# A change to a kernel

A Trainium2 kernel in raw Bass. Each change is traced through the code before it is run; then its result is given, and at the end why.

## The inputs

From the reference program:

~~~python
D_MODEL = 1024
BATCH = 1
SEQ = 512
DEPTH = 2
CHUNK = 64
N_META = 16
HEAD_DIM = 64
N_Q_HEADS = D_MODEL // HEAD_DIM
N_KV_HEADS = N_Q_HEADS // 4
GROUP = N_Q_HEADS // N_KV_HEADS
WINDOW = 128
WINDOW_CHUNKS = WINDOW // CHUNK
CONV_CH = D_MODEL
CONV_K = 31
D_FF = ((8 * D_MODEL // 3 + 127) // 128) * 128
Q_W = N_Q_HEADS * HEAD_DIM
KV_W = N_KV_HEADS * HEAD_DIM
P_IN = 2 * CONV_CH + Q_W + 2 * KV_W + 2 * D_MODEL
EPS = 1e-6
NEG = -1e30
kernel_name = "hybrid_conformer_swa_sink_meta"
_drawn_inputs = setup_inputs
def setup_inputs(seed: int = 0) -> dict:
    key = jax.random.key(seed)
    ks = jax.random.split(key, 24)
    nrm = lambda k, shape, s: jax.random.normal(k, shape, jnp.float32) * s
    gain = lambda k, shape: 1.0 + nrm(k, shape, 0.05)
    return {
        "x": nrm(ks[0], (BATCH, SEQ, D_MODEL), 1.0),
        "meta_tokens": nrm(ks[1], (N_META, D_MODEL), 1.0),
        "ffn1_norm": gain(ks[2], (DEPTH, D_MODEL)),
        "ffn1_w_in": nrm(ks[3], (DEPTH, D_MODEL, 2 * D_FF), D_MODEL ** -0.5),
        "ffn1_w_out": nrm(ks[4], (DEPTH, D_FF, D_MODEL), D_FF ** -0.5),
        "mix_norm": gain(ks[5], (DEPTH, D_MODEL)),
        "w_in": nrm(ks[6], (DEPTH, D_MODEL, P_IN), D_MODEL ** -0.5),
        "gate_bias": nrm(ks[7], (DEPTH, 2 * D_MODEL), 0.02),
        "conv_w": nrm(ks[8], (DEPTH, CONV_K, CONV_CH), CONV_K ** -0.5),
        "conv_b": nrm(ks[9], (DEPTH, CONV_CH), 0.02),
        "conv_ln_g": gain(ks[10], (DEPTH, CONV_CH)),
        "conv_ln_b": nrm(ks[11], (DEPTH, CONV_CH), 0.02),
        "conv_w_out": nrm(ks[12], (DEPTH, CONV_CH, D_MODEL), CONV_CH ** -0.5),
        "q_norm": gain(ks[13], (DEPTH, HEAD_DIM)),
        "k_norm": gain(ks[14], (DEPTH, HEAD_DIM)),
        "attn_sinks": nrm(ks[15], (DEPTH, N_Q_HEADS), 0.5),
        "attn_w_out": nrm(ks[16], (DEPTH, Q_W, D_MODEL), Q_W ** -0.5),
        "w_out": nrm(ks[17], (DEPTH, D_MODEL, D_MODEL), D_MODEL ** -0.5),
        "ffn2_norm": gain(ks[18], (DEPTH, D_MODEL)),
        "ffn2_w_in": nrm(ks[19], (DEPTH, D_MODEL, 2 * D_FF), D_MODEL ** -0.5),
        "ffn2_w_out": nrm(ks[20], (DEPTH, D_FF, D_MODEL), D_FF ** -0.5),
    }
def setup_inputs(seed=0):
    import zlib
    import numpy as np
    out = dict(_drawn_inputs(seed))
    spreads = {}
    factors = {'gate_bias': 8.0,
     'conv_b': 3.191,
     'conv_ln_b': 6.589,
     'q_norm': 8.0,
     'k_norm': 8.0,
     'attn_sinks': 8.0}
    for name, (base, spread) in spreads.items():
        noise = np.random.default_rng([zlib.crc32(name.encode()), seed]).standard_normal(out[name].shape)
        drawn = base * np.exp(spread * noise) if base else spread * noise
        out[name] = __import__('jax').numpy.asarray(drawn.astype(out[name].dtype))
    for name, factor in factors.items():
        out[name] = (out[name] * factor).astype(out[name].dtype)
    return out
~~~

## The kernel

This version passes the check below. Parts that the changes do not touch are left out, as marked.

~~~python
from contextlib import ExitStack
import concourse.bass as bass
from concourse import mybir
F32, F32R = mybir.dt.float32, mybir.dt.float32r
ACT = mybir.ActivationFunctionType
ALU = mybir.AluOpType
AX = mybir.AxisListType
P = 128
DEPTH, D, SEQ, META = 2, 1024, 512, 16
CHUNK, HD, CONV_K = 64, 64, 31
FF = 2816
NT = META + SEQ
NH = NT // 2
LAST = DEPTH - 1
KD, KF = D // P, FF // P
CHUNKS = ((0, 7), (7, 14), (14, KF))
STAGES = 2 * DEPTH
KP = KD // 2
# ... lines 19 to 31 left out
ROWS = R_CW + CONV_K
TB_GATE, TB_CONV = R_GA * DEPTH, R_CW * DEPTH
A, B, GA, GB = "a", "b", "ga", "gb"
# ... lines 35 to 53 left out
U_A, U_S12, U_S43, U_A22 = (0, 8), (2, 10), (4, 12), (6, 7)
BASE_UNITS, MORE_UNITS = 8, 6
T1, T3, T2, T4, B21, B22, B11 = range(7)
PRODUCT = {"P1": (U_A, 0, B11), "P2": (U_A, 1, B21), "P3": (U_S43, 0, B22), "P4": (U_A22, 0, T4),
# ... lines 58 to 107 left out
REGION = regions()
# ... lines 109 to 129 left out
def freed(j, part):
    s, c, i = chunk_of(j)
    product = {"A": "P2", "S12": "P6", "S43": "P7", "A22": "P4"}[part]
# ... lines 133 to 137 left out
    if after_mixer:
        m = {"A": 6, "S12": 7, "S43": 5, "A22": 4}[part]
        return USED["mix", s // 2, B_MO + m] if i or part == "A22" else 0
    if i == 0:
        return USED[product, j - 1]
    if part == "A22":
        return USED[product, j - 3]
    s, c, _ = chunk_of(j - 2)
    return USED["out", s, c, {"A": 6, "S12": 7, "S43": 5}[part]]
# ... lines 147 to 150 left out
def mix_freed(l, n):
# ... lines 152 to 155 left out
    if REGION[(2 * l + 1) * KF - 1] == 0:
# ... lines 157 to 169 left out
def build(nc, x, params, qk_gain, sinks, pairs, outs7, outs8, mixes, out):
    rows = lambda w: w.rearrange("l (k p) n -> p l k n", p=P)
    ctx = ExitStack()
    with ctx:
        def sb(name, shape, dt=F32, at=ctx):
            return at.enter_context(nc.sbuf_tensor(name, shape, dt))
        def sem(name):
            return ctx.enter_context(nc.semaphore(name))
        resid = sb("resid", [P, KD, NT])
        shared = ExitStack()
        x7h, x7l = sb("x7h", [P, KP, 7 * NH], F32R, shared), sb("x7l", [P, KP, 7 * NH], F32R, shared)
        tmp = sb("tmp", [P, 8 * NH], at=shared)
# ... lines 182 to 184 left out
        wha = sb("wha", [P, BASE_UNITS, KP, P], F32R)
        whole = ExitStack()
        wfa = sb("wfa", [P, BASE_UNITS, KP, P], at=whole)
        whole.close()
        wla = sb("wla", [P, BASE_UNITS, KP, P], F32R)
# ... lines 190 to 193 left out
        prm = sb("prm", [P, KD, DEPTH * ROWS])
        lp = sb("lp", [P, KD, ROWS])
        gnext = sb("gnext", [P, KD])
        qk = sb("qk", [HD, 4])
        gkq = sb("gkq", [HD, DEPTH])
        lgkq = sb("lgkq", [HD, 1])
        sink = sb("sink", [P, DEPTH, GROUPS, 2])
# ... lines 201 to 208 left out
        whb = sb("whb", [P, MORE_UNITS, KP, P], F32R, ffn)
        whole = ExitStack()
        wfb = sb("wfb", [P, MORE_UNITS, KP, P], at=whole)
        whole.close()
        wlb = sb("wlb", [P, MORE_UNITS, KP, P], F32R, ffn)
        raw = sb("raw", [P, 2, 4 * KP, P], at=ffn)
# ... lines 215 to 226 left out
        sb("spare", [P, (MORE_UNITS * 2 * KP * P + 8 * KP * P) - (KD * NT + U_SLOTS * (CONV_K - 1 + NT)
                         + 2 * (PAD + NT) + 2 * NT + NCH * HD + 4 * P)], at=mix)
        gates_at = ExitStack()
        ga, gb = sb("ga", [P, KD, NT], at=gates_at), sb("gb", [P, KD, NT], at=gates_at)
# ... lines 231 to 234 left out
        acc_m, sq_m = pflat[:, 0:NT], pflat[:, NT:3 * NT].rearrange("p (s n) -> p s n", s=2)
# ... lines 236 to 266 left out
        def units(bufs, u, n):
            t, u = (bufs[0], u) if u < BASE_UNITS else (bufs[1], u - BASE_UNITS)
            return t[:, u:u + n, :, :].rearrange("p u k c -> p (u k) c")
        hi_units, lo_units, f32_units = (wha, whb), (wla, wlb), (wfa, wfb)
        def of_pair(j):
            post = j // KF == STAGES - 1
            return first(post), half(post)
        def x_bank(j):
            _, c, i = chunk_of(j)
            n = CHUNKS[c][1] - CHUNKS[c][0]
            return (ptr, po[:, 2, :], po[:, 3, :])[(n - 1 - i) % 3][:, 0:of_pair(j)[1]]
        def y_bank(j):
            return pov[:, 0:of_pair(j)[1]]
        def z_bank(j):
            return po[:, 0, 0:of_pair(j)[1]]
# ... lines 282 to 287 stand in the diff
            last = s * KF + CHUNKS[c][1] - 1
            return (s * len(CHUNKS) + c) * KD + m + 1, OUT_UNITS[1 - REGION[last]][m % 3], CHUNKS[c][1] - CHUNKS[c][0]
        def out_load(s, c, m):
            return (s * len(CHUNKS) + c) * (3 if m % 3 < 2 else 2) + m // 3 + 1
        def mix_units(bufs, n):
            return units(bufs, MIX_UNITS[n % 4], 2)
        def mix_turn(l, n):
            return n % 4, (l * NBLK + n) // 4 + 1
        def x7_stage(s):
            return s
        def two(ap):
            return ap.rearrange("p (h n) -> p h n", h=2)
        def two1(ap):
            return ap.rearrange("p k (h n) -> p (k h) n", h=2)
# ... lines 302 to 307 stand in the diff
        ob_in, ob_hi, ob_lo = [sem(f"ob_in{s}") for s in range(3)], sem("ob_hi"), sem("ob_lo")
        b_done, t_step, x7_hi, x7_lo = sem("b_done"), sem("t_step"), sem("x7_hi"), sem("x7_lo")
        e1_done, e5_done, e6_done = sem("e1_done"), sem("e5_done"), sem("e6_done")
        c11_taken, c12_taken = sem("c11_taken"), sem("c12_taken")
        c22_taken, c21_taken = sem("c22_taken"), sem("c21_taken")
        gate_done, h_done = sem("gate_done"), sem("h_done")
        ffn_taken, res_done = sem("ffn_taken"), sem("res_done")
        blk_used = sem("blk_used")
        out_taken = sem("out_taken")
        x_in = [sem(f"x_in{k}") for k in range(KD)]
        par_in = sem("par_in")
        const_done, halves_done = sem("const_done"), sem("halves_done")
        gkq_done = sem("gkq_done")
        x_hi, x_sq, x_lo = sem("x_hi"), sem("x_sq"), sem("x_lo")
        acc_done = sem("acc_done")
# ... lines 323 to 353 left out
                return l * GROUPS * NPOS + g * (NPOS - 1) + pos - 1
            return (l * GROUPS + g) * NPOS + pos
        def o_from(l, b):
            return tok0(max(b * SB, lead(l)))
        def short(l, g, i):
            return l == LAST and (i < 2 or i > 2 and FILL[g][i - 3][0] in (GA, GB))
        @block.sync
        def _(sp):
            def load_x(k):
                sp.dma_start(resid[:, k, :], x[:, k, :]).then_inc(x_in[k], 16)
            def load_pair(j):
                j0, j1 = run_of(j)
# ... lines 366 to 371 stand in the diff
                sp.dma_start(raw[:, j % 2, 0:KP, :], pairs[j, :, 0:KP, :]).then_inc(raw22_in[j % 2], 16)
            def load_out(s, c, m):
                count, u, k = out_block(s, c, m)
                sp.wait_ge(blk_used, out_freed(s, c, m))
                n = count - 1 - (s * len(CHUNKS) + c) * KD
                i = s * len(CHUNKS) + c
                src = outs8[s * KD + n, :, :, :] if k == KD else outs7[(i - s) * KD + n, :, :, :]
                sp.dma_start(units(f32_units, u, 2)[:, 0:k, :], src).then_inc(ob_in[m % 3], 16)
            def stage(s):
                for c, (ta, tb) in enumerate(CHUNKS):
                    for t in range(ta, tb):
                        j = s * KF + t
                        if j + 2 < run_of(j)[1]:
                            load_pair(j + 2)
                        if t == tb - 2:
                            load_out(s, c, 0)
                        if t == tb - 1:
                            load_out(s, c, 1)
# ... lines 390 to 397 stand in the diff
                stage(2 * l)
                for g in range(GROUPS):
                    sp.wait_ge(kn_ready, l * GROUPS + g + 1)
                    sp.dma_start(kn[HD:P, PAD:], kn[0:HD, PAD:]).then_inc(kn_dup, 16)
                sp.wait_ge(blk_used, USED["mix", l, B_CONV])
                load_pair((2 * l + 1) * KF)
                load_pair((2 * l + 1) * KF + 1)
                stage(2 * l + 1)
            for m in range(KD):
                sp.wait_ge(res_done, (STAGES * len(CHUNKS) - 1) * KD + m + 1)
                sp.dma_start(out[:, m, :], resid[:, m, META:]).then_inc(fin_out, 16)
            sp.wait_ge(fin_out, 16 * KD)
        @block.gpsimd
        def _(pool):
            nc.gpsimd.memset(eps64[:, :], HD * EPS).then_inc(const_done, 1)
            nc.gpsimd.memset(ident[:, :], 0.0).then_inc(const_done, 1)
            nc.gpsimd.memset(ones[:, :], 1.0).then_inc(const_done, 1)
            nc.gpsimd.memset(eps1[:, :], EPS).then_inc(const_done, 1)
            pool.wait_ge(const_done, 4)
# ... lines 417 to 427 stand in the diff
                pool.wait_ge(blk_used, mix_freed(l, n))
                pool.dma_start(mix_units(hi_units, n), mixes[l * NBLK + n, :, :, :]).then_inc(w_hi[n % 4], 16)
            def mix_lo(l, n):
                pool.wait_ge(w_neg, l * NBLK + n + 1)
                pool.dma_start(mix_units(lo_units, n), mixes[l * NBLK + n, :, :, :], accum_op=ALU.add)\
                    .then_inc(w_lo[n % 4], 16)
            def stage(s):
                for c, (ta, tb) in enumerate(CHUNKS):
                    j0, j1 = s * KF + ta, s * KF + tb
                    more = j1 < run_of(j0)[1]
                    for j in range(j0, j1):
                        if j + 2 < j1:
                            base_lo(j + 2)
                        if j + 1 < j1:
                            base22_lo(j + 1)
                    if more:
# ... lines 444 to 452 stand in the diff
                mix_lo(l, 0)
                mix_hi(l, 1)
                for n in range(2, NBLK):
                    mix_hi(l, n)
                    mix_lo(l, n - 1)
                    if n == B_MO + 5:
                        base_lo((2 * l + 1) * KF)
                mix_lo(l, NBLK - 1)
                base22_lo((2 * l + 1) * KF)
                base_lo((2 * l + 1) * KF + 1)
                stage(2 * l + 1)
# ... lines 464 to 470 stand in the diff
                if n >= NBLK:
                    return
                s, turn = mix_turn(l, n)
                act.wait_ge(w_hi[s], turn * 16)
                func(mix_units(lo_units, n), mix_units(hi_units, n).bitcast(F32), ACT.Copy, scale=-1.0)\
                    .then_inc(w_neg, 1)
            def base_hi(j):
                act.wait_ge(raw_in[j % 2], 16 * (j // 2 + 1))
                if freed(j, "A"):
# ... lines 480 to 485 stand in the diff
                act.wait_ge(raw22_in[j % 2], 16 * (j // 2 + 1))
                if freed(j, "A22"):
# ... lines 488 to 493 stand in the diff
            def sum_hi(j, part):
                act.wait_ge(s_sum, 4 * j + 2 * part + 2)
                u = (U_S12, U_S43)[part][REGION[j]]
                func(units(hi_units, u, 2), units(f32_units, u, 2), ACT.Copy).then_inc(s_hi, 1)
            def out_hi(s, c, m):
                if m >= KD:
                    return
                _, u, k = out_block(s, c, m)
                act.wait_ge(ob_in[m % 3], 16 * out_load(s, c, m))
                func(units(hi_units, u, 2)[:, 0:k, :], units(f32_units, u, 2)[:, 0:k, :], ACT.Copy).then_inc(ob_hi, 1)
            def copy_e1(j):
                act.wait_ge(blk_used, USED["P1", j])
# ... lines 506 to 510 left out
                func(scratch(j)[3], z_bank(j), ACT.Copy).then_inc(e5_done, 1)
            def copy_e6(j):
                act.wait_ge(blk_used, USED["P6", j])
                act.wait_ge(c11_taken, j + 1)
                func(scratch(j)[4], x_bank(j), ACT.Copy).then_inc(e6_done, 1)
            def silu(j):
                act.wait_ge(gate_done, 2 * j + 2)
                act.wait_ge(h_done, j)
                func(scratch(j)[1], scratch(j)[0], ACT.Silu).then_inc(silu_done, 1)
            def inner_hi(j):
                act.wait_ge(h_done, j + 1)
                a, w = of_pair(j)
                func(hh[:, chunk_of(j)[2], a:a + 2 * w], scratch(j)[2], ACT.Copy, scale=-1.0).then_inc(h_hi, 1)
# ... lines 524 to 539 stand in the diff
            def x_parts(l, which, m, s, gain):
                act.wait_ge(acc_done, norm(l, which) * (KD + 2) + m + 1)
                xm = resid[:, m, :]
                func(xh[:, m, :], xm, ACT.Identity, scale=gain).then_inc(x_hi, 1)
                func(sq_m[:, s, :], xm, ACT.Square).then_inc(x_sq, 1)
            def gain_of(row, m):
                if row is None:
                    return gnext[:, bass.ds(m, 1)]
                return lp[:, bass.ds(m, 1), row:row + 1].rearrange("p a b -> p (a b)")
            def std(l, which):
                act.wait_ge(stat_ready, norm(l, which) + 1)
                post = drops(l, which)
                func(cols(t0[:, :], post), bank(pstat, post), ACT.Sqrt, bias=eps1[:, :], scale=1.0 / D)\
                    .then_inc(std_ready, 1)
            def outer(l, m, which, row):
                lw, ww = (l, which) if which < 3 else (l + 1, 0)
                if lw == DEPTH:
# ... lines 557 to 562 left out
            def ffn(l, f):
                s = 2 * l + f
                last_chunk = len(CHUNKS) - 1
                for c, (ta, tb) in enumerate(CHUNKS):
                    j0, j1 = s * KF + ta, s * KF + tb
                    more = j1 < run_of(j0)[1]
                    for j in range(j0, j1):
# ... lines 570 to 574 left out
                        if j + 2 < j1:
                            base_hi(j + 2)
                        elif j + 1 == j1:
                            out_hi(s, c, 0)
                            if more:
                                base_hi(j1)
# ... lines 581 to 588 left out
                        if j + 1 < j1:
                            base22_hi(j + 1)
# ... lines 591 to 595 left out
                    if more:
                        sum_hi(j1, 0)
                        base22_hi(j1)
                        sum_hi(j1, 1)
                    for m in range(KD):
                        if m:
                            out_hi(s, c, m + 2)
                        if m == KD - 1 and more:
                            base_hi(j1 + 1)
                        if c == last_chunk:
                            if f == 0 and m == 0:
                                act.wait_ge(lay, l + 1)
                            if f == 0 and m in (5, 7):
                                neg(l, B_MIX + (m - 5) // 2)
                            act.wait_ge(res_done, out_block(s, c, m)[0])
# ... lines 611 to 628 stand in the diff
                if i == (lead(l) if b == 0 else 0):
                    act.wait_ge(m_ready, (l * GROUPS + g) * NBAT + b + 1)
                for h in range(2):
                    scale, bias = qrms[:, b * SB + i, h:h + 1], negm[:, i, h:h + 1]
                    at = (2 * i + h) * WK
                    func(pw[:, (b + 1) % 2, at:at + WK], score(i, h),
                         ACT.Exp, scale=scale, bias=bias, accum_out=psum[:, i, h:h + 1])
                if i == SB - 1:
                    func(sexp[:, :, :], sdif[:, :, :], ACT.Exp).then_inc(exp_done, 1)
            def take_pt(l, g, pos):
                if pos < lead(l):
                    return
                n = place(l, g, pos)
# ... lines 642 to 661 left out
            def fill_tanh(l, g, i):
# ... lines 663 to 668 left out
                else:
                    buf, row = (ga, R_GA) if kind == GA else (gb, R_GB)
# ... lines 671 to 673 left out
            def square_q(l, g, j):
                act.wait_ge(out_taken, tile(l, T_MIX) + g * GB_N + j + 3)
                a = first(l == LAST)
                func(qsq[:, a:, j], qb[:, a:, j], ACT.Square).then_inc(qsq_ready, 1)
            for l in range(DEPTH):
                ffn(l, 0)
                for g in range(GROUPS):
# ... lines 681 to 699 left out
                    func(t0[0:HD, :], kvp[0:HD, PAD:], ACT.Square).then_inc(ksq_ready, 1)
# ... lines 701 to 743 left out
                for k in range(KD):
                    act.wait_ge(ln_d, l * KD + k + 1)
                    act.wait_ge(ln_acc, l * LN_SUMS + KD - 1 + max(k - 1, 0))
                    func(sq_m[:, k % 2, a:], cv[:, k, a:], ACT.Square).then_inc(ln_sq, 1)
# ... lines 748 to 768 left out
                for m in range(KD):
                    neg(l, B_MO + 3 + m)
                    if m == 1:
                        base_hi(j0)
# ... lines 773 to 776 left out
                    if m == 5:
                        base22_hi(j0)
                    if m == 7:
                        base_hi(j0 + 1)
# ... lines 781 to 784 left out
        def _(pe):
            mm, tr = nc.tensor.matmul, nc.tensor.transpose
            def products(l, n, out_slot, kt, mh_, ml_, begin=True, last=True, before=None, mid=None,
                         k0=0, done=True, post=False):
                s, turn = mix_turn(l, n)
                wh, wl = mix_units(hi_units, n), mix_units(lo_units, n)
# ... lines 791 to 804 left out
            def seventh(name, j, bank, begin=True, ks=range(KP), before=None):
                part, at, operand = PRODUCT[name]
                u, w = part[REGION[j]] + at, of_pair(j)[1]
                hi, lo = units(hi_units, u, 1), units(lo_units, u, 1)
                cols7 = slice(operand * w, (operand + 1) * w)
                for kp in ks:
                    if before:
                        before(kp)
                    for p, (a, b) in enumerate(((hi, x7h), (hi, x7l), (lo, x7h))):
                        ins = mm(bank, a[:, kp, :], b[:, kp, cols7], start=begin and kp == 0 and p == 0,
                                 stop=kp == KP - 1 and p == 2, skip_group_check=True)
                if KP - 1 in ks:
                    ins.then_inc(blk_used, 1)
            def free(l, t):
                pe.wait_ge(out_taken, tile(l, t) + 1)
            def stat(l, which):
                acc = acc_m
                pe.wait_ge(acc_done, (norm(l, which) + 1) * (KD + 2))
                for h, t, width in pieces(drops(l, which)):
                    ins = mm(pstat[:, h, 0:width], ones[:, :], acc[:, t:t + width], start=True, stop=True)
                ins.then_inc(stat_ready, 1)
            def x_tile(l, which):
                return lambda k: pe.wait_ge(x_lo, l * KD + k + 1)
            def late_products(j):
                pe.wait_ge(s_lo, 2 * j + 2)
                pe.wait_ge(e6_done, j + 1)
                pe.wait_ge(c12_taken, j + 1)
                seventh("P7", j, x_bank(j), begin=False)
            def last_product(j):
                pe.wait_ge(a22_lo[j % 2], 16 * (j // 2 + 1))
                pe.wait_ge(c22_taken, j + 1)
                seventh("P4", j, x_bank(j), begin=False)
            def out_products(s, c, m, ks):
                count, u, n = out_block(s, c, m)
                hi, lo = units(hi_units, u, 2), units(lo_units, u, 2)
                j0 = s * KF + CHUNKS[c][0]
                post = s == STAGES - 1
                for k in ks:
                    if m == 0 and k >= n - 2:
                        pe.wait_ge(h_lo, j0 + k + 1)
                    for p, (a, b) in enumerate(((hi, hh), (hi, hl), (lo, hh))):
                        for h, t, width in pieces(post):
                            ins = mm(po[:, 2 * ps(m) + h, 0:width], a[:, k, :], b[:, k, t:t + width],
                                     start=k == 0 and p == 0, stop=k == n - 1 and p == 2, skip_group_check=True)
                if n - 1 in ks:
                    ins.then_inc(blk_used, 1)
            def ffn(l, f):
                s, which = 2 * l + f, 2 * f
                for c, (ta, tb) in enumerate(CHUNKS):
                    j0, j1 = s * KF + ta, s * KF + tb
                    before_c = (s * len(CHUNKS) + c) * KD
                    def bank_free(m):
                        if c == 0 and s % 2:
                            pe.wait_ge(out_taken, tile(l, T_MO) + m + 3)
                        elif c or s:
                            pe.wait_ge(ffn_taken, before_c - KD + m + 1)
                    for j in range(j0, j1):
                        X, Y, Z = x_bank(j), y_bank(j), z_bank(j)
                        opening = j == s * KF
                        if j == j0:
                            bank_free(6)
                        if j > 2:
                            pe.wait_ge(c21_taken, j - 2)
                        pe.wait_ge(a_lo[j % 2], 16 * (j // 2 + 1))
                        if opening:
                            x7 = lambda part: lambda kp: pe.wait_ge(x7_lo, (s * KP + kp) * 2 + part)
                            early = range(KP - 1)
                            seventh("P1", j, X, ks=early, before=x7(1))
                            if j:
                                pe.wait_ge(c11_taken, j)
                            seventh("P2", j, Y, ks=early, before=x7(1))
                            pe.wait_ge(s_lo, 2 * j + 1)
                            bank_free(7)
                            if j:
                                pe.wait_ge(c12_taken, j)
                            seventh("P5", j, Z, ks=early, before=x7(2))
                            late = range(KP - 1, KP)
                            seventh("P1", j, X, ks=late, before=x7(1))
                            seventh("P2", j, Y, ks=late, before=x7(1))
# ... lines 884 to 1026 left out
            for l in range(DEPTH):
# ... lines 1028 to 1031 left out
                def ln_sum(count, done):
                    pe.wait_ge(ln_acc, l * LN_SUMS + count)
                    for h, t, width in pieces(post):
                        ins = mm(pstat[:, h, 0:width], ones[:, :], acc_m[:, t:t + width],
# ... lines 1036 to 1048 left out
                    products(l, B_MO + m, ps(m), KD, mh, ml, post=post,
                             before=(lambda k: pe.wait_ge(mg_lo, l * KD + k + 1)) if m == 0 else None)
                ffn(l, 1)
        @block.vector
        def _(dve):
            tt, ts, stt = nc.vector.tensor_tensor, nc.vector.tensor_scalar, nc.vector.scalar_tensor_tensor
            flat = lambda ap: ap.rearrange("p k n -> p (k n)")
            def at(ap, m, t=0):
                return flat(ap[:, bass.ds(m, 1), t:])
            for h in range(2):
                for half in range(2):
                    nc.vector.memset(halves[h * HD:(h + 1) * HD, half:half + 1], float(h == half))\
                        .then_inc(halves_done, 1)
# ... lines 1062 to 1069 stand in the diff
                stt(xl[:, m, :], resid[:, m, :], gain, xh[:, m, :].bitcast(F32), ALU.mult, ALU.subtract)\
                    .then_inc(x_lo, 1)
                add_squares(n, m, 0)
            def add_squares(n, m, t):
                dve.wait_ge(x_sq, n * KD + m + 1)
                dve.wait_ge(acc_done, n * (KD + 2) + m + 2)
                tt(acc_m[:, t:], acc_m[:, t:], sq_m[:, m % 2, t:], ALU.add).then_inc(acc_done, 1)
            def x7_operands(l, which, s, m):
# ... lines 1078 to 1090 stand in the diff
                stt(part(T2), part(T1), -1.0, part(B22), ALU.mult, ALU.subtract).then_inc(t_step, 1)
                dve.wait_ge(t_step, 4 * k + 3)
                stt(part(T4), part(T2), -1.0, part(B21), ALU.mult, ALU.subtract).then_inc(t_step, 1)
# ... lines 1094 to 1100 stand in the diff
            def sum12(j):
                dve.wait_ge(raw_in[j % 2], 16 * (j // 2 + 1))
                dve.wait_ge(raw22_in[j % 2], 16 * (j // 2 + 1))
                tile4 = lambda i: raw[:, j % 2, i * KP:(i + 1) * KP, :]
                s12 = units(f32_units, U_S12[REGION[j]], 2)
                if freed(j, "S12"):
                    dve.wait_ge(blk_used, freed(j, "S12"))
                tt(s12[:, 0:KP, :], tile4(0), tile4(3), ALU.add).then_inc(s_sum, 1)
                dve.wait_ge(s_sum, 4 * j + 1)
                tt(s12[:, KP:, :], tile4(1), s12[:, 0:KP, :], ALU.add).then_inc(s_sum, 1)
            def sum43(j):
                tile4 = lambda i: raw[:, j % 2, i * KP:(i + 1) * KP, :]
                s12 = units(f32_units, U_S12[REGION[j]], 2)
                s43 = units(f32_units, U_S43[REGION[j]], 2)
                if freed(j, "S43"):
                    dve.wait_ge(blk_used, freed(j, "S43"))
                dve.wait_ge(s_sum, 4 * j + 2)
                tt(s43[:, 0:KP, :], tile4(2), s12[:, KP:, :], ALU.add).then_inc(s_sum, 1)
                tt(s43[:, KP:, :], tile4(1), tile4(3), ALU.add).then_inc(s_sum, 1)
            def sum_lo(j, part):
                dve.wait_ge(s_hi, 2 * j + part + 1)
                if part == 0:
                    dve.wait_ge(s_sum, 4 * j + 3)
                u = (U_S12, U_S43)[part][REGION[j]]
                tt(units(lo_units, u, 2), units(f32_units, u, 2), units(hi_units, u, 2).bitcast(F32), ALU.subtract)\
                    .then_inc(s_lo, 1)
            def out_lo(s, c, m):
                if m >= KD:
                    return
                count, u, k = out_block(s, c, m)
                dve.wait_ge(ob_hi, count)
                tt(units(lo_units, u, 2)[:, 0:k, :], units(f32_units, u, 2)[:, 0:k, :],
# ... lines 1133 to 1147 stand in the diff
                                      single[:, :, :, bass.ds(l, 1)].rearrange("p k r o -> p k (r o)"))
                nc.vector.tensor_copy(lp[:, :, R_GA:R_CW], prm[:, :, bass.ds(l * 2 + TB_GATE, 2)])
                nc.vector.tensor_copy(lp[:, :, R_CW:], prm[:, :, bass.ds(l * CONV_K + TB_CONV, CONV_K)])
                if l < LAST:
                    nc.vector.tensor_copy(gnext[:, :], prm[:, :, bass.ds(l + R_FFN1 * DEPTH + 1, 1)].rearrange(
                        "p k o -> p (k o)"))
                nc.vector.tensor_copy(lgkq[:, :], gkq[:, bass.ds(l, 1)])
                nc.vector.tensor_copy(lsink[:, :, :], sink[:, bass.ds(l, 1), :, :].rearrange(
                    "p l g h -> p (l g) h")).then_inc(lay0, 1)
                dve.wait_ge(lay0, l + 1)
                ts(lsink[:, :, :], lsink[:, :, :], -1.0, None, ALU.mult)
                ts(lp[:, :, R_GA:R_GB + 1], lp[:, :, R_GA:R_GB + 1], 0.5, None, ALU.mult).then_inc(lay, 1)
                dve.wait_ge(lay, l + 1)
# ... lines 1161 to 1166 left out
            def gate(j, h):
# ... lines 1168 to 1170 left out
                if h == 0:
# ... lines 1172 to 1174 left out
                    tt(g, y_bank(j), copy, ALU.add).then_inc(c11_taken, 1)
# ... lines 1176 to 1179 left out
                else:
                    dve.wait_ge(blk_used, USED["P3", j])
                    dve.wait_ge(e6_done, j + 1)
                    tt(g, z_bank(j), copy, ALU.add).then_inc(c12_taken, 1)
                    dve.wait_ge(c12_taken, j + 1)
                tt(g, g, rms[:, a + h * w:a + (h + 1) * w], ALU.mult).then_inc(gate_done, 1)
            def up2(j):
# ... lines 1187 to 1191 left out
                tt(scratch(j)[2][:, w:], x_bank(j), scratch(j)[3], ALU.add).then_inc(c22_taken, 1)
            def inner(j):
# ... lines 1194 to 1197 left out
                tt(h[:, 0:w], x_bank(j), silu[:, 0:w], ALU.mult).then_inc(c21_taken, 1)
                dve.wait_ge(c22_taken, j + 1)
                tt(h[:, w:], h[:, w:], silu[:, w:], ALU.mult).then_inc(h_done, 1)
            def inner_lo(j):
# ... lines 1202 to 1204 left out
                stt(hl[:, i, a:a + 2 * w], scratch(j)[2], -1.0, hh[:, i, a:a + 2 * w].bitcast(F32), ALU.mult,
                    ALU.subtract).then_inc(h_lo, 1)
            def ffn(l, f):
                s = 2 * l + f
                post = s == STAGES - 1
                for c, (ta, tb) in enumerate(CHUNKS):
                    j0, j1 = s * KF + ta, s * KF + tb
                    more = j1 < run_of(j0)[1]
                    for j in range(j0, j1):
# ... lines 1214 to 1220 left out
                        if j + 1 < j1:
                            sum43(j + 1)
# ... lines 1223 to 1241 left out
                    if last and lw < DEPTH:
                        nc.vector.memset(acc_m, 0.0).then_inc(acc_done, 2)
                    for m in range(KD):
                        if m == 0 and more:
                            sum43(j1)
# ... lines 1247 to 1254 left out
                        stt(cols(t0[:, :], post), slot(ps(m), post), 0.5, cols(rms[:, :], post), ALU.mult, ALU.mult)\
# ... lines 1256 to 1258 left out
                        tt(resid[:, m, a:], resid[:, m, a:], t0[:, a:], ALU.add).then_inc(res_done, 1)
                        if last and f == 0:
                            x_lo_part(l, 1, m, m % 2, lp[:, m, R_MIX:R_MIX + 1])
                        elif last and lw < DEPTH:
                            x7_operands(lw, 0, s + 1, m)
            def mixer_out(l):
                j0 = (2 * l + 1) * KF
                post = l == LAST
                nc.vector.memset(acc_m, 0.0).then_inc(acc_done, 2)
                for m in range(KD):
                    if m == 1:
                        sum12(j0)
                        sum43(j0)
# ... lines 1272 to 1274 left out
                    stt(cols(resid[:, m, :], post), slot(ps(m), post), 0.5, cols(resid[:, m, :], post), ALU.mult,
                        ALU.add).then_inc(out_taken, 1)
                    x7_operands(l, 2, 2 * l + 1, m)
            def taps(l, begin, last):
                a = first(l == LAST)
                for j, k in ORDER[begin:last]:
                    u = ub[:, j % U_SLOTS, k + a:k + NT]
                    w = lp[:, j, R_CW + k:R_CW + k + 1]
                    if k == 0:
                        dve.wait_ge(u_ready, l * KD + j + 1)
                        ts(cv[:, j, a:], u, w, lp[:, j, R_CB:R_CB + 1], ALU.mult, ALU.add).then_inc(conv_step, 1)
                    else:
                        dve.wait_ge(conv_step, l * KD * CONV_K + STEP_OF[j, k - 1])
                        stt(cv[:, j, a:], u, w, cv[:, j, a:], ALU.mult, ALU.add).then_inc(conv_step, 1)
            def take(l, g, i):
# ... lines 1290 to 1295 left out
                else:
                    kind, j = FILL[g][i - 3]
                    if kind == A:
                        if j >= U_SLOTS:
                            dve.wait_ge(conv_step, l * KD * CONV_K + STEP_OF[j - U_SLOTS, CONV_K - 1])
                        stt(two(ub[:, j % U_SLOTS, CONV_K - 1:]), slot(ps(n)), 0.5, two(rms[:, :]),
                            ALU.mult, ALU.mult).then_inc(out_taken, 1)
                        return
                    dst = t1[:, :] if kind == B else (ga if kind == GA else gb)[:, j, :]
                post = short(l, g, i)
                tt(cols(dst, post), slot(ps(n), post), cols(rms[:, :], post), ALU.mult).then_inc(out_taken, 1)
            def glu(l, g, i):
# ... lines 1308 to 1312 left out
                stt(u, t1[:, :], 1.0, u, ALU.add, ALU.mult).then_inc(u_ready, 1)
                return 1
            def head_rms(l, g):
# ... lines 1316 to 1320 left out
                ts(nqrms[:, :, :], qrms[:, :, :], -1.0, None, ALU.mult)
                nc.vector.reciprocal(t0[0:HD, :], t0[0:HD, :]).then_inc(krms_ready, 1)
                dve.wait_ge(krms_ready, n + 1)
                stt(kn[0:HD, PAD:], kvp[0:HD, PAD:], lgkq[:, :], t0[0:HD, :], ALU.mult, ALU.mult)\
                    .then_inc(kn_ready, 1)
            MAX_STEPS, DEN_STEPS = 2, 2
            def row_max(l, g, b):
# ... lines 1328 to 1338 left out
                tt(negm[:, :, :], smax[:, :, :], nqrms[:, b * SB:(b + 1) * SB, :], ALU.mult)\
# ... lines 1340 to 1342 left out
                tt(negm[:, :, :], negm[:, :, :], ns, ALU.min).then_inc(neg_step, 1)
                dve.wait_ge(neg_step, n + 1)
                tt(sdif[:, :, :], negm[:, :, :], ns, ALU.subtract).then_inc(m_ready, 1)
            def norm_p(l, g, b):
                n = (l * GROUPS + g) * NBAT + b
                dve.wait_ge(exp_done, n + 1)
                tt(rden[:, :, :], psum[:, :, :], sexp[:, :, :], ALU.add).then_inc(den_step, 1)
# ... lines 1350 to 1355 left out
                tt(w[:, r:, :], w[:, r:, :], rd[:, r:, :].to_broadcast([P, 2 * SB - r, WK]), ALU.mult)\
                    .then_inc(p_ready, 1)
            def o_lo_part(l, g, b):
# ... lines 1359 to 1362 left out
                tt(al[:, js, a:z], src, ah[:, js, a:z].bitcast(F32), ALU.subtract).then_inc(o_lo, 1)
            for l in range(DEPTH):
# ... lines 1365 to 1402 left out
                def take_att(m):
                    ready(l, B_ATT + m)
                    stt(cols(gb[:, m, :], post), cols(gb[:, m, :], post), 1.0, slot(ps(m), post), ALU.add, ALU.mult)\
# ... lines 1406 to 1413 left out
                for k in range(1, KD):
                    if k > 1:
                        dve.wait_ge(ln_acc, n + k - 1)
                    tt(acc_m[:, a:], cv[:, 0, a:] if k == 1 else acc_m[:, a:], cv[:, k, a:], ALU.add)\
# ... lines 1418 to 1423 left out
                for k in range(KD + 1):
                    if k < KD:
                        stt(cols(cv[:, k, :], post), bank(pstat, post), -1.0 / D, cols(cv[:, k, :], post), ALU.mult,
                            ALU.add).then_inc(ln_d, 1)
                    if k:
                        dve.wait_ge(ln_sq, l * KD + k)
                        if k == 1:
                            nc.vector.tensor_copy(acc_m[:, a:], sq_m[:, 0, a:]).then_inc(ln_acc, 1)
                        else:
                            dve.wait_ge(ln_acc, n + KD - 1 + k - 1)
                            tt(acc_m[:, a:], acc_m[:, a:], sq_m[:, (k - 1) % 2, a:], ALU.add).then_inc(ln_acc, 1)
# ... lines 1435 to 1441 left out
                for k in range(KD + 1):
                    if k < KD:
                        tt(cv[:, k, a:], cv[:, k, a:], rms[:, a:], ALU.mult).then_inc(ln_y, 1)
                    if k:
                        dve.wait_ge(ln_hi, l * KD + k)
                        tt(xl[:, k - 1, a:], cv[:, k - 1, a:], xh[:, k - 1, a:].bitcast(F32), ALU.subtract)\
# ... lines 1448 to 1452 left out
                for m in range(KD):
# ... lines 1454 to 1456 left out
                    stt(cols(t1[:, :], post), cols(ga[:, m, :], post), 1.0, slot(ps(m), post), ALU.add, ALU.mult)\
                        .then_inc(out_taken, 1)
                    dve.wait_ge(out_taken, tile(l, T_CONV) + m + 3)
                    tt(t1[:, a:], t1[:, a:], gb[:, m, a:], ALU.add).then_inc(mg_sum, 1)
                    dve.wait_ge(mg_hi, l * KD + m + 1)
                    tt(ml[:, m, a:], t1[:, a:], mh[:, m, a:].bitcast(F32), ALU.subtract).then_inc(mg_lo, 1)
                mixer_out(l)
                ffn(l, 1)
def laid_out(inputs):
# ... lines 1466 to 1469 left out
    rows += [f["gate_bias"].reshape(2 * DEPTH, D), f["conv_w"].reshape(DEPTH * CONV_K, D)]
# ... lines 1471 to 1474 left out
    for l in range(DEPTH):
# ... lines 1476 to 1484 left out
    heads = f["attn_sinks"].reshape(DEPTH, GROUPS, 2, 2).transpose(2, 0, 1, 3)
    return {
        "x": tiles(np.concatenate([f["meta_tokens"], f["x"][0]])),
        "params": tiles(np.concatenate(rows)),
# ... lines 1489 to 1508 left out
~~~

## The check

Each version is built for the chip and then run in the instruction-level simulator with its race detector on. The run must end, and the outputs must be finite and agree with the reference within bounds. A version can fail by a data race, a semaphore race, a deadlock, NaN or inf, wrong values, a read of memory that it has not written, or a refusal by the build. The simulator fills memory that was never written with NaN and refuses most reads of bytes that still belong to an earlier tile.

## Change 1, to the kernel above

~~~diff
--- before.py
+++ after.py
@@ -282,6 +282,10 @@
         def scratch(j):
             w = of_pair(j)[1]
             return tmp[:, 0:2 * w], tmp[:, 2 * w:4 * w], tmp[:, 4 * w:6 * w], tmp[:, 6 * w:7 * w], tmp[:, 7 * w:8 * w]
+        def x7_scratch(s, kp):
+            if s == 0 and kp % 2:
+                return ga[:, 0:KP, :].rearrange("p k n -> p (k n)")
+            return tmp[:, :]
         def ps(n):
             return (n + 1) % 2
         def out_block(s, c, m):
@@ -302,6 +306,7 @@
         w_hi, w_neg = [sem(f"w_hi{s}") for s in range(4)], sem("w_neg")
         w_lo = [sem(f"w_lo{s}") for s in range(4)]
         raw_in, raw22_in = [sem(f"raw_in{s}") for s in range(2)], [sem(f"raw22_in{s}") for s in range(2)]
+        prm_in = sem("prm_in")
         a_hi, a_neg, a_lo = sem("a_hi"), sem("a_neg"), [sem(f"a_lo{s}") for s in range(2)]
         a22_hi, a22_neg, a22_lo = sem("a22_hi"), sem("a22_neg"), [sem(f"a22_lo{s}") for s in range(2)]
         s_sum, s_hi, s_lo = sem("s_sum"), sem("s_hi"), sem("s_lo")
@@ -366,6 +371,9 @@
                 if j - 2 >= j0:
                     sp.wait_ge(a_hi, j - 1)
                     sp.wait_ge(s_sum, 4 * (j - 1))
+                if j == 2:
+                    sp.wait_ge(a_lo[0], 16)
+                    sp.wait_ge(a22_lo[0], 16)
                 sp.dma_start(raw[:, j % 2, KP:4 * KP, :], pairs[j, :, KP:4 * KP, :]).then_inc(raw_in[j % 2], 16)
                 if j - 2 >= j0:
                     sp.wait_ge(a22_hi, j - 1)
@@ -390,8 +398,10 @@
                             load_out(s, c, 2)
                     for m in range(KD - 3):
                         load_out(s, c, m + 3)
+            load_x(0)
+            load_x(1)
             load_pair(0)
-            for k in range(KD):
+            for k in range(2, KD):
                 load_x(k)
             load_pair(1)
             for l in range(DEPTH):
@@ -417,11 +427,11 @@
             nc.gpsimd.affine_select(out=ident[:, :], in_=ident[:, :], compare_op=ALU.not_equal, fill=1.0,
                                     base=0, pattern=[[-1, P]], channel_multiplier=1).then_inc(const_done, 1)
             def base_lo(j):
-                pool.wait_ge(a_neg, j + 1)
+                pool.wait_ge(a_neg, j)
                 pool.dma_start(units(lo_units, U_A[REGION[j]], 2), pairs[j, :, KP:3 * KP, :], accum_op=ALU.add)\
                     .then_inc(a_lo[j % 2], 16)
             def base22_lo(j):
-                pool.wait_ge(a22_neg, j + 1)
+                pool.wait_ge(a22_neg, j)
                 pool.dma_start(units(lo_units, U_A22[REGION[j]], 1), pairs[j, :, 0:KP, :], accum_op=ALU.add)\
                     .then_inc(a22_lo[j % 2], 16)
             def mix_hi(l, n):
@@ -444,9 +454,25 @@
                         base_lo(j1)
                         base22_lo(j1)
                         base_lo(j1 + 1)
-            base_lo(0)
-            base22_lo(0)
-            base_lo(1)
+            def squares(m):
+                pool.wait_ge(x_in[m], 16)
+                pool.wait_ge(acc_done, m + 1)
+                nc.gpsimd.tensor_tensor(sq_m[:, m % 2, :], resid[:, m, :], resid[:, m, :], ALU.mult).then_inc(x_sq, 1)
+                pool.wait_ge(x_sq, m + 1)
+                pool.wait_ge(acc_done, m + 2)
+                nc.gpsimd.tensor_tensor(acc_m, acc_m, sq_m[:, m % 2, :], ALU.add).then_inc(acc_done, 1)
+            pool.wait_ge(a_hi, 1)
+            nc.gpsimd.tensor_tensor(units(lo_units, U_A[REGION[0]], 2), raw[:, 0, KP:3 * KP, :],
+                                    units(hi_units, U_A[REGION[0]], 2).bitcast(F32), ALU.subtract)\
+                .then_inc(a_lo[0], 16)
+            for m in range(KD):
+                squares(m)
+                if m == 3:
+                    base_lo(1)
+            pool.wait_ge(a22_hi, 1)
+            nc.gpsimd.tensor_tensor(units(lo_units, U_A22[REGION[0]], 1), raw[:, 0, 0:KP, :],
+                                    units(hi_units, U_A22[REGION[0]], 1).bitcast(F32), ALU.subtract)\
+                .then_inc(a22_lo[0], 16)
             for l in range(DEPTH):
                 stage(2 * l)
                 mix_hi(l, 0)
@@ -464,7 +490,7 @@
         @block.scalar
         def _(act):
             func = nc.scalar.activation
-            act.dma_start(prm[:, :, :], params).then_inc(par_in, 16)
+            act.dma_start(prm[:, :, :], params).then_inc(prm_in, 16)
             act.dma_start(qk[:, :], qk_gain).then_inc(par_in, 16)
             act.dma_start(sink[:, :, :, :], sinks).then_inc(par_in, 16)
             def neg(l, n):
@@ -480,6 +506,8 @@
                     act.wait_ge(blk_used, freed(j, "A"))
                 hi = units(hi_units, U_A[REGION[j]], 2)
                 func(hi, raw[:, j % 2, KP:3 * KP, :], ACT.Copy).then_inc(a_hi, 1)
+                if j == 0:
+                    return
                 act.wait_ge(a_hi, j + 1)
                 func(units(lo_units, U_A[REGION[j]], 2), hi.bitcast(F32), ACT.Copy, scale=-1.0).then_inc(a_neg, 1)
             def base22_hi(j):
@@ -488,6 +516,8 @@
                     act.wait_ge(blk_used, freed(j, "A22"))
                 hi = units(hi_units, U_A22[REGION[j]], 1)
                 func(hi, raw[:, j % 2, 0:KP, :], ACT.Copy).then_inc(a22_hi, 1)
+                if j == 0:
+                    return
                 act.wait_ge(a22_hi, j + 1)
                 func(units(lo_units, U_A22[REGION[j]], 1), hi.bitcast(F32), ACT.Copy, scale=-1.0)\
                     .then_inc(a22_neg, 1)
@@ -524,16 +554,19 @@
             def x7_parts(l, which, s, m, gain):
                 n = norm(l, which)
                 a, w = of_pair(s * KF)
-                act.wait_ge(acc_done, n * (KD + 2) + m + 1)
                 kp, odd = divmod(m, 2)
-                if m > 1:
-                    act.wait_ge(x7_lo, (s * KP + kp) * 2)
+                tmp = x7_scratch(s, kp)
+                if s:
+                    act.wait_ge(acc_done, n * (KD + 2) + m + 1)
+                if m > (1 if s else 3):
+                    act.wait_ge(x7_lo, (s * KP + kp - (s == 0)) * 2)
                 func(tmp[:, 4 * w:6 * w] if odd else tmp[:, 6 * w:8 * w], resid[:, m, a:], ACT.Identity,
                      scale=gain).then_inc(b_done, 1)
                 if odd:
                     act.wait_ge(b_done, s * KD + m + 1)
                     func(x7h[:, kp, 4 * w:7 * w], tmp[:, 4 * w:7 * w], ACT.Copy).then_inc(x7_hi, 1)
-                func(sq_m[:, m % 2, a:], resid[:, m, a:], ACT.Square).then_inc(x_sq, 1)
+                if s:
+                    func(sq_m[:, m % 2, a:], resid[:, m, a:], ACT.Square).then_inc(x_sq, 1)
                 if odd:
                     act.wait_ge(t_step, (s * KP + kp + 1) * 4)
                     func(x7h[:, kp, 0:4 * w], tmp[:, 0:4 * w], ACT.Copy).then_inc(x7_hi, 1)
@@ -611,18 +644,17 @@
                             outer(l, m, 1 if f == 0 else 3, R_MIX if f == 0 else None)
             act.wait_ge(const_done, CONSTS)
             func(negm[:, 0, 0:1], eps1[:, :], ACT.Copy).then_inc(pt_ready, 1)
-            act.wait_ge(par_in, 48)
-            base_hi(0)
+            act.wait_ge(prm_in, 16)
             for m in range(KD):
                 act.wait_ge(x_in[m], 16)
                 x7_parts(0, 0, 0, m, prm[:, m, R_FFN1 * DEPTH:R_FFN1 * DEPTH + 1])
                 if m == 1:
-                    base22_hi(0)
-                if m == 3:
-                    base_hi(1)
+                    base_hi(0)
                 if m == 5:
                     sum_hi(0, 0)
+            base22_hi(0)
             sum_hi(0, 1)
+            base_hi(1)
             def attn_exp(l, g, b, i):
                 if b == 0 and i < lead(l):
                     return
@@ -1062,8 +1094,6 @@
             nc.vector.memset(acc_m, 0.0).then_inc(acc_done, 2)
             nc.vector.memset(sdif[:, :, :], 0.0).then_inc(out_taken, 2)
             nc.vector.memset(smax[:, :, :], 0.0).then_inc(o_lo, 1)
-            dve.wait_ge(par_in, 48)
-            tt(gkq[:, :], qk[:, 0:DEPTH], qk[:, DEPTH:], ALU.mult).then_inc(gkq_done, 1)
             def x_lo_part(l, which, m, s, gain):
                 n = norm(l, which)
                 dve.wait_ge(x_hi, l * KD + m + 1)
@@ -1078,13 +1108,15 @@
                 n = norm(l, which)
                 a, w = of_pair(s * KF)
                 kp, odd = divmod(m, 2)
-                part = lambda i, o=1: tmp[:, i * w:(i + o) * w]
+                scr7 = x7_scratch(s, kp)
+                part = lambda i, o=1: scr7[:, i * w:(i + o) * w]
                 b12 = part(7)
                 k = s * KP + kp
                 dve.wait_ge(b_done, s * KD + m + 1)
                 if not odd:
                     tt(part(T1), part(B11), b12, ALU.subtract).then_inc(t_step, 1)
-                    add_squares(n, m, a)
+                    if s:
+                        add_squares(n, m, a)
                     return
                 tt(part(T3), part(B22), b12, ALU.subtract).then_inc(t_step, 1)
                 dve.wait_ge(t_step, 4 * k + 1)
@@ -1094,7 +1126,8 @@
                 dve.wait_ge(x7_hi, 2 * k + 1)
                 tt(x7l[:, kp, 4 * w:7 * w], part(B21, 3), x7h[:, kp, 4 * w:7 * w].bitcast(F32), ALU.subtract)\
                     .then_inc(x7_lo, 1)
-                add_squares(n, m, a)
+                if s:
+                    add_squares(n, m, a)
                 dve.wait_ge(x7_hi, 2 * k + 2)
                 tt(x7l[:, kp, 0:4 * w], part(T1, 4), x7h[:, kp, 0:4 * w].bitcast(F32), ALU.subtract)\
                     .then_inc(x7_lo, 1)
@@ -1133,15 +1166,19 @@
                    units(hi_units, u, 2)[:, 0:k, :].bitcast(F32), ALU.subtract).then_inc(ob_lo, 1)
             for k in range(KD):
                 x7_operands(0, 0, 0, k)
-                if k == 4:
+                if k == 3:
                     sum12(0)
-                    sum43(0)
-                if k == 6:
+                if k == 5:
                     sum_lo(0, 0)
+            sum43(0)
             sum_lo(0, 1)
             def layer_params(l):
                 dve.wait_ge(x_sq, norm(l, 0) * KD + KD)
                 dve.wait_ge(x7_lo, (2 * l + 1) * KD)
+                if l == 0:
+                    dve.wait_ge(prm_in, 16)
+                    dve.wait_ge(par_in, 32)
+                    tt(gkq[:, :], qk[:, 0:DEPTH], qk[:, DEPTH:], ALU.mult).then_inc(gkq_done, 1)
                 dve.wait_ge(gkq_done, 1)
                 single = prm[:, :, 0:TB_GATE].rearrange("p k (r l) -> p k r l", l=DEPTH)
                 nc.vector.tensor_copy(lp[:, :, 0:R_GA],
~~~

### Trace

1. The diff, in order.
- `x7_scratch(s, kp)`: for s = 0 and odd kp the scratch is `ga[:, 0:KP, :]`, otherwise `tmp`.
- New semaphore `prm_in`.
- `load_pair(2)` gains waits on `a_lo[0]` and `a22_lo[0]`. `load_x(0)` and `load_x(1)` go before `load_pair(0)`.
- `base_lo` and `base22_lo` wait for `a_neg` and `a22_neg` at j instead of j + 1.
- The Pool queue gets `squares(m)` and two subtractions that make the j = 0 low parts.
- On ACT, `prm` signals `prm_in`, `base_hi(0)` and `base22_hi(0)` skip the negation, `x7_parts` drops `Square` and the `acc_done` wait at s = 0, and the prologue is reordered.
- On DVE, the `gkq` product moves into `layer_params(0)`, `add_squares` is skipped at s = 0, and `sum12`, `sum_lo` and `sum43` are reordered.

2. Scratch size. `ga[:, 0:KP, :]` holds 4 × 528 = 2112 elements per partition. Eight parts of w = 264 also make 2112, so `7 * w:8 * w` fits. In `x7_parts` the local name `tmp` is bound before its first use, and `x7_scratch` reads the outer one.

3. Does scratch reuse lose a guard? kp 0 uses `tmp`, kp 1 `ga`, kp 2 `tmp`, kp 3 `ga`. At m = 4 the ACT wait is `x7_lo` ≥ 2, both DVE subtractions of kp 0. At m = 6 it is 4, those of kp 1. The second subtraction waits for `x7_hi` at 2k + 2, so ACT's own scratch reads are covered too. Each part is written before it is read: `b_done` covers B11, B12, B21 and B22, and `t_step` covers the T parts. What shares bytes with `ga` lies in left-out lines and cannot be decided here.

4. Squares on Pool. The memset raises `acc_done` to 2. For m = 0 the waits are 1 and 2, then the add gives 3. For m = 4 the square waits for 5, which is the add of m = 2 finishing with the same `sq_m` slot, and the add waits for 6, that of m = 3. For m = 7 the last value is 10 = KD + 2, which `stat` awaits. `x_sq` ends at 8 = KD, as `layer_params(0)` needs. The explicit waits also meet the Trainium skill's rule (GPSIMD Engine Reference) that consecutive Pool instructions are not a barrier between Q7 cores. All operands are in SBUF, so the PSUM ban is not touched.

5. Low parts of pair 0. Pool waits for `a_hi` ≥ 1. ACT issued that copy only after `raw_in[0]` ≥ 16, so `raw` and the high part are both present. `.then_inc(a_lo[0], 16)` gives PE the 16 it awaits at j = 0. For j = 1 the negation brings `a_neg` to 1, and `base_lo(1)` waits for 1. For j = 2 both are 2. The 22 part follows the same count. `load_pair(2)` overwrites `raw[:, 0]` only after both Pool reads, thanks to `a_lo[0]` and `a22_lo[0]` at 16, plus the old `a_hi` and `s_sum` waits.

6. Parameters. ACT reads gains after `prm_in` ≥ 16. DVE uses gains only through ACT's results in the prologue. `qk` and `sink` now make 32 on `par_in`, and `layer_params(0)` waits for 32 before the `gkq` product, then for `gkq_done` ≥ 1. These counts agree.

7. ACT prologue by hand. Order: `x7_parts` 0, 1, `base_hi(0)`, 2, 3, 4, 5, `sum_hi(0, 0)`, 6, 7, `base22_hi(0)`, `sum_hi(0, 1)`, `base_hi(1)`. `sum_hi(0, 0)` waits for `s_sum` ≥ 4·0 + 0 + 2 = 2. `sum_hi(0, 1)` waits for 4.

8. DVE prologue by hand. Order: `x7_operands` 0 to 3, `sum12(0)`, `x7_operands` 4 and 5, `sum_lo(0, 0)`, `x7_operands` 6 and 7, `sum43(0)`, `sum_lo(0, 1)`. `sum12(0)` needs `raw_in[0]` and `raw22_in[0]` at 16. Those loads are issued by SP with no guard at j = 0. Its two additions take `s_sum` to 1 and then 2. ACT passes `sum_hi(0, 0)` and raises `s_hi` to 1.

9. Can `sum_lo(0, 0)` pass at k = 5? Its waits are `dve.wait_ge(s_hi, 2 * j + part + 1)`, here 1, which is met, and then
`if part == 0: dve.wait_ge(s_sum, 4 * j + 3)`, here 3. The value is 2. The third increment is the first `tt` of `sum43(0)`, `tt(s43[:, 0:KP, :], tile4(2), s12[:, KP:, :], ALU.add).then_inc(s_sum, 1)`. That instruction now stands after the loop, behind this wait on the same DVE queue. In the old order `sum43(0)` ran at k = 4, before `sum_lo(0, 0)` at k = 6, so 3 was available.

10. Could another line supply the increment? The printed increments of `s_sum` are two in `sum12` and two in `sum43`. The ends 4(j − 1) in `load_pair`, and 4j + 2 and 4j + 4 in `sum_hi`, fit exactly four per pair, all from these functions. Every call of them is on DVE, and any call for j = 1 lies behind the blocked wait in the `ffn` loop. The changed hunks add no other increment and leave the wait as it was.

11. What the block stops. DVE never reaches `x7_operands` 6. ACT can issue its even part for m = 6 and, at m = 7, the copy of `4 * w:7 * w`, but then `act.wait_ge(t_step, 16)` stays unmet because kp 3 makes no steps. PE waits for `x7_lo` of kp 3 and for `s_lo` ≥ 1. Pool can finish its squares, yet stops at `a22_hi` ≥ 1, which ACT would signal after the loop. No engine can free DVE.

12. Weighing. The self-block on `s_sum` ≥ 3 is certain on every schedule and sits in the prologue. The new Pool accesses before it are ordered by `x_in`, `acc_done`, `x_sq` and `a_hi`, and the remaining open point, the aliasing of `ga`, shows no fault in the printed lines. The forecast is a deadlock with DVE held in `sum_lo(0, 0)`.

Verdict before the run: it deadlocks (chance of passing: 3 in 100).

### Result

The version deadlocked.

~~~text
DeadlockException: Deadlock detected!
simulate(): machine quiescent with 21 timeline(s) still parked — deadlock:
  core 0 I-1712: parked on SemWait { wait: SyncWait { sync_type: semaphore, id: 131, ant_name: Some("t_step"), wait_mode: sem_ge_imm, wait_value: Some(16), wait_reg: None }, receive_overhead_ns: 8 }
  core 0 I-25039: parked on SemWait { wait: SyncWait { sync_type: semaphore, id: 122, ant_name: Some("s_sum"), wait_mode: sem_ge_imm, wait_value: Some(3), wait_reg: None }, receive_overhead_ns: 7 }
[cut]
~~~

## Trying a fix

Step 9 found this. `s_sum` with wait value 3 is DVE's wait in `sum_lo(0, 0)`; `t_step` 16 is ACT's at m = 7. The cut hides the rest. `wfb` and `wlb` share bytes, so the wait protects `s12`: `sum43(0)` must move before it.

~~~diff
--- before.py
+++ after.py
@@ -1169,7 +1169,7 @@
                 if k == 3:
                     sum12(0)
+                    sum43(0)
                 if k == 5:
                     sum_lo(0, 0)
-            sum43(0)
             sum_lo(0, 1)
             def layer_params(l):
~~~

`sum12(0)` and `sum43(0)` now bring `s_sum` to 4 before k = 5, with no wait on a later ACT step, so `sum_lo(0, 0)` passes and `x7_operands` 6 and 7 make `t_step` 16. Pool's `base_lo(1)` waits for ACT's final `base_hi(1)`, but ACT's prologue needs nothing from Pool. No space or count changes. The bytes shared with `ga` and the left-out users of `par_in` remain the risk; a pass is likely. Chance of passing: 82 in 100.

The patched version stopped with an error in the simulator.

~~~text
RuntimeError: Attempt to update semaphore #116 a_lo0 in software dma but it must start at 0 and instead its value is 16
~~~

### A second try, on top of the first

The first fault is gone, and one it hid now shows. Pool reaches `base_lo(2)` only after `a22_hi` 1 and `a_neg` 2, so ACT has left the prologue. Semaphore #116, `a_lo0`, is `a_lo[0]`. Change 1 lets the pair 0 subtraction raise it with `.then_inc(a_lo[0], 16)`; its first DMA, the accumulate of `base_lo(2)`, then finds 16 where the message demands 0. The Trainium skill (DMA: Bandwidth & Descriptors) likewise asks for a dedicated semaphore, 0 at first DMA use. `a22_lo[0]` has the same slip in `base22_lo(2)`. A repair needs separate semaphores for the two subtractions and their readers. Even pairs then count 16 * (j // 2), odd pairs as before: 16 * ((j + 1) // 2) for both.

~~~diff
--- before.py
+++ after.py
@@ -308,4 +308,5 @@
         raw_in, raw22_in = [sem(f"raw_in{s}") for s in range(2)], [sem(f"raw22_in{s}") for s in range(2)]
         prm_in = sem("prm_in")
+        pair0_lo, pair0_lo22 = sem("pair0_lo"), sem("pair0_lo22")
         a_hi, a_neg, a_lo = sem("a_hi"), sem("a_neg"), [sem(f"a_lo{s}") for s in range(2)]
         a22_hi, a22_neg, a22_lo = sem("a22_hi"), sem("a22_neg"), [sem(f"a22_lo{s}") for s in range(2)]
@@ -373,6 +374,6 @@
                     sp.wait_ge(s_sum, 4 * (j - 1))
                 if j == 2:
-                    sp.wait_ge(a_lo[0], 16)
-                    sp.wait_ge(a22_lo[0], 16)
+                    sp.wait_ge(pair0_lo, 1)
+                    sp.wait_ge(pair0_lo22, 1)
                 sp.dma_start(raw[:, j % 2, KP:4 * KP, :], pairs[j, :, KP:4 * KP, :]).then_inc(raw_in[j % 2], 16)
                 if j - 2 >= j0:
@@ -465,5 +466,5 @@
             nc.gpsimd.tensor_tensor(units(lo_units, U_A[REGION[0]], 2), raw[:, 0, KP:3 * KP, :],
                                     units(hi_units, U_A[REGION[0]], 2).bitcast(F32), ALU.subtract)\
-                .then_inc(a_lo[0], 16)
+                .then_inc(pair0_lo, 1)
             for m in range(KD):
                 squares(m)
@@ -473,5 +474,5 @@
             nc.gpsimd.tensor_tensor(units(lo_units, U_A22[REGION[0]], 1), raw[:, 0, 0:KP, :],
                                     units(hi_units, U_A22[REGION[0]], 1).bitcast(F32), ALU.subtract)\
-                .then_inc(a22_lo[0], 16)
+                .then_inc(pair0_lo22, 1)
             for l in range(DEPTH):
                 stage(2 * l)
@@ -864,5 +865,8 @@
                 seventh("P7", j, x_bank(j), begin=False)
             def last_product(j):
-                pe.wait_ge(a22_lo[j % 2], 16 * (j // 2 + 1))
+                if j:
+                    pe.wait_ge(a22_lo[j % 2], 16 * ((j + 1) // 2))
+                else:
+                    pe.wait_ge(pair0_lo22, 1)
                 pe.wait_ge(c22_taken, j + 1)
                 seventh("P4", j, x_bank(j), begin=False)
@@ -898,5 +902,8 @@
                         if j > 2:
                             pe.wait_ge(c21_taken, j - 2)
-                        pe.wait_ge(a_lo[j % 2], 16 * (j // 2 + 1))
+                        if j:
+                            pe.wait_ge(a_lo[j % 2], 16 * ((j + 1) // 2))
+                        else:
+                            pe.wait_ge(pair0_lo, 1)
                         if opening:
                             x7 = lambda part: lambda kp: pe.wait_ge(x7_lo, (s * KP + kp) * 2 + part)
~~~

`a_lo[0]` and `a22_lo[0]` are now raised by DMAs alone and start at 0. PE awaits 16 at j = 1 and 2, then 32 at j = 3 and 4, which matches the DMAs issued. SP still waits for both Pool reads before `raw[:, 0]` is overwritten. The new risks are two more semaphores and a wait on the old counts in left-out PE lines, which would deadlock. The bytes shared with `ga` stay open. A pass is more likely than not. Chance of passing: 80 in 100.

The patched version passed the check.

Both faults are cured: the second run got past the deadlock, and the last passed (the patched version was not run on a chip). No run tested the `a_lo` and `a22_lo` halves apart. The change's late place for `sum43(0)` is given up. The first try's "ACT's prologue needs nothing from Pool" is false: it opens with `act.wait_ge(const_done, CONSTS)`, which Pool's memsets help raise.

## Why change 1 failed

A queue cannot pass a wait whose only producer is issued later on that queue. In the starting kernel `sum43(0)` at k = 4 preceded `sum_lo(0, 0)` at k = 6. The Trainium skill's page on debugging hangs lists unsatisfiable semaphore waits as a cause, so a chip would hang too (not run). The second rule is the one that the error message and the DMA page quoted in the second try share: a software DMA's semaphore must be 0 at its first DMA. Before the change, DMAs alone raised `a_lo[0]` and `a22_lo[0]`.

The trace in hindsight. Step 9 decided the deadlock, with step 10 ruling out other producers. Step 5 missed the second fault: it matched the counts but did not ask whether a compute instruction may raise a semaphore before its first DMA does.

Step 11 has two false details. "Pool can finish its squares" is wrong: after `squares(3)` comes `base_lo(1)`, whose `a_neg` ≥ 1 needs `base_hi(1)`, behind ACT's parked `t_step` wait, so Pool stops with four squares done. "PE waits for `x7_lo` of kp 3" is wrong: the early products need only kp 0 to 2, and PE parks on `s_lo` ≥ 1, which comes before the late ones.

Step 3 left the aliasing of `ga` to left-out lines; the patched version passed with that scratch in use, so the check found no fault in it.

To carry over. When a change moves one of several calls that raise a shared semaphore, recount the value at every wait on the same queue between the old place and the new one, including waits inside helper functions that the diff leaves alone; then check the waits on other queues that need the moved increment. When a compute instruction takes over a software DMA's work, move its increment to a semaphore that no DMA raises, and recount the waits on the DMA's semaphore.
